# A change to a kernel

A Trainium2 kernel in raw Bass. Each change is traced through the code before it is run; then its result is given, and at the end why.

## The inputs

From the reference program:

~~~python
D_MODEL = 1024
BATCH = 1
SEQ = 512
DEPTH = 1
DEC_BATCH = 8
DEC_SEQ = 8
PAST_LEN = 512
PAGE_SIZE = 128
NSA_HEADS = 8
NSA_KV_HEADS = 2
NSA_GROUP = NSA_HEADS // NSA_KV_HEADS
HEAD_DIM = 64
CMP_LEN = 32
CMP_STRIDE = 16
CMP_HIDDEN = 4 * HEAD_DIM
SEL_BLOCK = 64
SEL_TOP = 16
WINDOW = 512
WIN_Q_BLOCK = 128
SEL_Q_BLOCK = 64
DN_HEADS = 8
DN_HEAD_DIM = 64
CONV_W = 4
DN_CHUNK = 64
NUM_BUCKETS = 32
MAX_DISTANCE = 128
N_GROUPS = 4
EXPERTS_PER_GROUP = 8
N_EXPERTS = N_GROUPS * EXPERTS_PER_GROUP
TOP_K_IN_GROUP = 2
D_EXPERT = D_MODEL // 4
EPS = 1e-6
NEG_INF = -1e30
F32 = jnp.float32
NSA_Q_DIM = NSA_HEADS * HEAD_DIM
NSA_KV_DIM = NSA_KV_HEADS * HEAD_DIM
DN_DIM = DN_HEADS * DN_HEAD_DIM
DN_CONV_DIM = 3 * DN_DIM
MIX_WIDTH = NSA_Q_DIM + DN_DIM
IN_SPLITS = (NSA_Q_DIM, NSA_KV_DIM, NSA_KV_DIM, NSA_KV_DIM, NSA_KV_DIM, NSA_KV_DIM, NSA_KV_DIM,
             3 * NSA_HEADS, DN_CONV_DIM, DN_HEADS, DN_HEADS, DN_DIM)
IN_DIM = sum(IN_SPLITS)
~~~

The reference program's inputs, by name, type and shape:

~~~text
x_prompt: float32 [1, 512, 1024]
x_sample: float32 [8, 8, 1024]
cache_cmp_k: float32 [1, 40, 128, 2, 64]
cache_cmp_v: float32 [1, 40, 128, 2, 64]
cache_sel_k: float32 [1, 40, 128, 2, 64]
cache_sel_v: float32 [1, 40, 128, 2, 64]
cache_win_k: float32 [1, 8, 512, 2, 64]
cache_win_v: float32 [1, 8, 512, 2, 64]
state_delta: float32 [1, 8, 8, 64, 64]
state_conv: float32 [1, 8, 3, 1536]
page_table: int32 [8, 4]
c_prompt: float32 [1, 1024]
c_sample: float32 [8, 1024]
rel_bias: float32 [32, 8]
w_ada: float32 [1, 1024, 6144]
b_ada: float32 [1, 6144]
norm_mix_g: float32 [1, 1024]
norm_ffn_g: float32 [1, 1024]
w_in: float32 [1, 1024, 3368]
cmp_pos_k: float32 [1, 32, 64]
cmp_w1_k: float32 [1, 2048, 256]
cmp_w2_k: float32 [1, 256, 64]
cmp_pos_v: float32 [1, 32, 64]
cmp_w1_v: float32 [1, 2048, 256]
cmp_w2_v: float32 [1, 256, 64]
conv_w: float32 [1, 4, 1536]
dn_a_log: float32 [1, 8]
dn_dt_bias: float32 [1, 8]
dn_norm_g: float32 [1, 64]
w_out: float32 [1, 1024, 1024]
router_group_w: float32 [1, 1024, 4]
router_group_b: float32 [1, 4]
router_expert_w: float32 [1, 1024, 32]
router_expert_b: float32 [1, 32]
expert_w_gate: float32 [1, 32, 1024, 256]
expert_w_up: float32 [1, 32, 1024, 256]
expert_w_down: float32 [1, 32, 256, 1024]
final_norm_g: float32 [1024]
~~~

## The kernel

This version passes the check below. Parts that the changes do not touch are left out, as marked.

~~~python
from contextlib import ExitStack
import math
import numpy as np
import concourse.bass as bass
from concourse import mybir
F32 = mybir.dt.float32
I32 = mybir.dt.int32
ALU = mybir.AluOpType
ACT = mybir.ActivationFunctionType
AX = mybir.AxisListType.X
P = 128
D = 1024
KD = D // P
SEQ = 512
NB = 8
TS = 8
NTOK = SEQ + NB * TS
TILES = 5
PT = SEQ // P
# ... lines 20 to 22 left out
PAGES = PAST // PAGE
NPOOL = NB * PAGES * 5 // 4
H = 8
KV = 2
G = H // KV
# ... lines 28 to 30 left out
NCMP = (SEQ - CMP_LEN) // CMP_STRIDE + 1
assert NCMP == (LS - CMP_LEN) // CMP_STRIDE + 1
CMP_HIDDEN = 256
BUCKETS = 32
# ... lines 35 to 37 left out
CW = 4
NE = 32
# ... lines 40 to 43 left out
NEG = -1e30
SCALE = HD ** -0.5
IN_DIM = 3368
Q0, KV0, GL0, QKV0, BETA0, GATE0 = 0, 512, 1280, 1304, 2840, 2856
ZA = QKV0 - KV0
ZB = IN_DIM - BETA0
ZW = ZA + ZB
Z_GL, Z_B, Z_A, Z_DG = 768, ZA, ZA + 8, ZA + 16
NSEQ = NB + 1
RB_C = 519
RB_W = 1040
STRIP = 896
VAR = [0] * PT + [1]
ROWS = [P] * PT + [NB * TS]
def bucket_edges():
    half = BUCKETS // 2
    edges, last = [], -1
    for n in range(RB_C + 1):
        b = n if n < half else min(BUCKETS - 1, half + int(math.log(n / half) / math.log(MAXDIST / half) * half + 1e-9))
        if b != last:
            assert b == last + 1
            edges.append(n)
            last = b
    assert len(edges) == BUCKETS
    return edges
class Chain:
    def __init__(self, eng, sem):
        self.eng, self.sem, self.n = eng, sem, 0
    def __call__(self, ins):
        self.n += 1
        ins.then_inc(self.sem, 1)
        self.eng.wait_ge(self.sem, self.n)
class Bufs:
    pass
def spread_rows(eng, m, dst, first, n, done):
    eng.dma_start(dst[:, 0].rearrange("p a d -> p (a d)"), m.mod_dram.ap()[0, first * D:(first + n) * D].partition_broadcast(P)).then_inc(done, 16)
    for b in range(NB):
        eng.dma_start(dst[b * TS:(b + 1) * TS, 1].rearrange("p a d -> p (a d)"),
                      m.mod_dram.ap()[1 + b, first * D:(first + n) * D].partition_broadcast(TS)).then_inc(done, 16)
SPREAD_DMAS = 1 + NB
# ... lines 84 to 96 stand in the diff
    edges = bucket_edges()
    WA = 2 * D
    WB = 4 * D
    HALF = NTOK // 2
    groups = [(KV0, ZA // 2, False), (KV0 + ZA // 2, ZA // 2, False), (BETA0, ZB, False),
              (QKV0, 512, True), (QKV0 + 512, 512, True), (QKV0 + 1024, 512, True), (Q0, 512, True)]
    QG = 6
    slot_dmas = [[], [], []]
    for g in range(len(groups)):
        slot_dmas[g % 3].append(KD * KV if g == QG else 1)
    units = []
    for g, (c, w, chan) in enumerate(groups):
        for i in range(4 if chan else TILES):
            units.append((g, i))
    last_unit = [max(n for n, u in enumerate(units) if u[0] == g) + 1 for g in range(len(groups))]
# ... lines 112 to 120 stand in the diff
            return ctx.enter_context(nc.sbuf_tensor(name, shape, F32))
        wring = tb("wring", [P, 3, KD, ZB])
        hT = tb("hT", [P, KD, NTOK])
        x_last = tb("x_last", [P, D])
        spare = m.raw[:, 1]
        small = tb("small", [P, CONVD])
# ... lines 127 to 129 left out
        cT = tb("cT", [P, KD, NSEQ])
        vecT = tb("vecT", [P, 3 * KD])
        modT = tb("modT", [P, 2, KD, NSEQ])
        ssq = tb("ssq", [P, 3, TILES])
        rbT = tb("rbT", [H, BUCKETS])
        hist = small[0:NB * (CW - 1), :]
        convw = small[32:32 + CW, :]
# ... lines 137 to 148 stand in the diff
        block = ctx.enter_context(nc.Block())
# ... lines 150 to 156 stand in the diff
                else:
                    ch = (g - 3) * 4 + i
                    copy(m.xc[:, ch, CW - 1:CW - 1 + HALF], PS[:, b, 0:HALF])
                    copy(m.xc[:, ch, CW - 1 + HALF:CW - 1 + SEQ], PS[:, b + 1, 0:SEQ - HALF])
                    copy(m.xc[:, ch, CW - 1 + SEQ:].rearrange("p (b j) -> p b j", j=TS + CW - 1)[:, :, CW - 1:],
                         PS[:, b + 1, SEQ - HALF:HALF].rearrange("p (b j) -> p b j", j=TS)).then_inc(done, 1)
            else:
                r = ROWS[i]
                o = (0, ZA // 2, ZA)[g]
                dst = m.z[0:r, i, o:o + w]
                if i == PT:
                    copy(dst[:, 0:w // 2], PS[0:r, b, 0:w // 2])
                    copy(dst[:, w // 2:], PS[r:2 * r, b, 0:w // 2]).then_inc(done, 1)
                    return
                src = PS[0:r, b, 0:w] if w <= 512 else PS[0:r, b:b + 2, 0:w // 2]
# ... lines 172 to 186 stand in the diff
                    sp.wait_ge(z_ps, last_unit[g - 3])
                if g == QG:
                    for k in range(KD):
                        for v in range(KV):
                            sp.dma_start(wring[:, g % 3, k, 0:512].rearrange("p (g v d) -> p g v d", v=KV, g=G)[:, :, v],
                                         wv[:, k, v * G * HD:(v + 1) * G * HD].rearrange("p (g d) -> p g d", g=G)).then_inc(w_in[g % 3], 16)
                else:
# ... lines 194 to 211 stand in the diff
                sp.dma_start(gain2[strip(j), :], t["norm_ffn_g"][0, j * 512:(j + 1) * 512].partition_broadcast(NSEQ)).then_inc(bb_in, 16)
            rest(0)
            rest(1)
            weights(3)
            rest(2)
            rest(3)
            weights(4)
            rest(4)
            rest(5)
            weights(5)
            rest(6)
            rest(7)
            weights(6)
            sp.wait_ge(b_ps, KD)
            sp.wait_ge(pt_in, 16)
            load_pages(nc, sp, 0, NB // 2, m, t["cache_cmp_v"], raw[1], m.raw_in[1])
            sp.wait_ge(b_ok, 6)
            for j in range(4):
                sp.dma_start(m.mod_dram.ap()[:, WA:].rearrange("s (q j n) -> j s q n", j=4, n=512)[j], rowsB[strip(j)]).then_inc(b_out, 16)
# ... lines 231 to 233 left out
        def _(pool):
            link = Chain(pool, pchain)
            link(nc.gpsimd.memset(m.ident[:], 0.0))
            nc.gpsimd.affine_select(out=m.ident[:], in_=m.ident[:], compare_op=ALU.not_equal, fill=1.0, base=0,
                                    pattern=[[-1, P]], channel_multiplier=1).then_inc(ident_ok, 1)
# ... lines 239 to 258 left out
            for c in range(2):
                link(nc.gpsimd.tensor_copy(m.chunk[:, c, :].rearrange("p (a j) -> p a j", j=HD),
                                           m.same[:, 0, c * HD:(c + 1) * HD].unsqueeze(1).to_broadcast([P, 2, HD])))
# ... lines 262 to 269 left out
                link(nc.gpsimd.affine_select(out=u, in_=u, compare_op=ALU.is_ge, fill=0.0, base=2 * w - 1 if l else 0,
                                             pattern=[[2 * w, nb], [0, 2], [0, w]], channel_multiplier=-1))
            for c in range(2):
                r = slice(c * HD, (c + 1) * HD)
                link(nc.gpsimd.tensor_copy(m.levelC[r], level[r, :, r]))
                link(nc.gpsimd.tensor_copy(m.upincC[r], m.upinc[r, :, r]))
# ... lines 276 to 282 stand in the diff
            pool.dma_start(m.rb_rep.ap()[0:P, :], rows[0].partition_broadcast(P)).then_inc(rb_out, 16)
            pool.dma_start(m.rb_rep.ap()[P:P + TS, :], rows[1].partition_broadcast(TS)).then_inc(rb_out, 16)
            pool.wait_ge(b_ps, KD - 1)
            pool.wait_ge(pt_in, 16)
            load_pages(nc, pool, 0, NB, m, t["cache_cmp_k"], raw[0], m.raw_in[0])
            pool.wait_ge(rb_out, 48)
        @block.scalar
        def _(act):
            act.dma_start(crow[0:1, :], t["c_prompt"]).then_inc(c_in, 16)
            act.dma_start(crow[1:NSEQ, :], t["c_sample"]).then_inc(c_in, 16)
            with nc.allow_non_contiguous_dma(reason="256 words, transposed"):
                act.dma_start(rbT[:, :], t["rel_bias"].rearrange("b h -> h b")).then_inc(rb_in, 16)
            act.dma_start(vecs[0:2 * KD, :], t["b_ada"][0, 0:WA].rearrange("(k p) -> k p", p=P)).then_inc(v_in, 16)
# ... lines 296 to 321 stand in the diff
                    evacuate(act, n, nc.scalar.copy, z_a)
                    if n == LAST_A:
                        act.wait_ge(b_ps, KD)
                        act.wait_ge(pt_in, 16)
                        load_pages(nc, act, NB - 2, NB, m, t["cache_cmp_v"], raw[1], m.raw_in[1])
# ... lines 327 to 389 stand in the diff
                    for j in range(4):
                        V.tensor_tensor(rowsB[strip(j)], PS[strip(j), 6:8, :], rowsB[strip(j)], ALU.add).then_inc(b_ok, 1)
                    dve.wait_ge(b_ok, 4)
                    for j in range(2):
                        V.scalar_tensor_tensor(out=rowsB[strip(j), 1, :], in0=rowsB[strip(j), 1, :], scalar=1.0, in1=gain2[strip(j), :],
                                               op0=ALU.add, op1=ALU.mult).then_inc(b_ok, 1)
        @block.tensor
        def _(pe):
            MM = nc.tensor.matmul
# ... lines 399 to 437 stand in the diff
                    pe.wait_ge(hist_ok, 13)
                for q in range(8):
# ... lines 440 to 455 stand in the diff
                        last = MM(PS[:, b + 1, 0:HALF], lhs, hT[:, k, HALF:NTOK], **s)
                    else:
                        r = ROWS[i]
                        lhs = hT[:, k, i * P:i * P + r]
                        if i == PT:
                            MM(PS[0:r, b, 0:w // 2], lhs, wring[:, g % 3, k, 0:w // 2], **s)
                            last = MM(PS[r:2 * r, b, 0:w // 2], lhs, wring[:, g % 3, k, w // 2:w], **s)
                        elif w <= 512:
                            last = MM(PS[0:r, b, 0:w], lhs, wring[:, g % 3, k, 0:w], **s)
                        else:
# ... lines 466 to 479 stand in the diff
NHC = CMP_HIDDEN // P
LP = CMP_LEN // 2
NPAIR = PAST // 2
assert (NCMP - 1) * CMP_STRIDE + CMP_LEN <= PAST
SEL_K, WIN_K = 0, 1
NCOL = NSEQ * NCMP
OCT = CMP_STRIDE // 2
NOCT = NPAIR // OCT
HCOL = NSEQ * NOCT
XS = CW - 1 + SEQ
XW = XS + NB * (TS + CW - 1)
def keep_busy(nc, bank, lhs, rhs, count):
    for _ in range(count):
        nc.tensor.matmul(bank, lhs, rhs, start=True, stop=True)
def load_pages(nc, eng, first, last, m, pool_rows, dst, done):
    with nc.Fori(first, last, engines=[eng.engine]) as b:
        for pg in range(PAGES):
            page = eng.value_load(m.pt[0:1, bass.ds(b * PAGES + pg, 1)], min_val=0, max_val=NPOOL - 1)
            eng.dma_start(dst[:, bass.ds(b * PAGES + pg, 1), :].rearrange("p o n -> p (o n)"),
                          pool_rows[0, bass.ds(page, 1)].rearrange("o p k d -> (o p) (k d)")).then_inc(done, 16)
def load_page_pairs(nc, eng, first, last, m, pools, dsts, done):
    with nc.Fori(first, last, engines=[eng.engine]) as b:
        for pg in range(PAGES):
            page = eng.value_load(m.pt[0:1, bass.ds(b * PAGES + pg, 1)], min_val=0, max_val=NPOOL - 1)
            for pool_rows, dst in zip(pools, dsts):
                eng.dma_start(dst[:, bass.ds(b * PAGES + pg, 1), :].rearrange("p o n -> p (o n)"),
                              pool_rows[0, bass.ds(page, 1)].rearrange("o p k d -> (o p) (k d)")).then_inc(done, 16)
def stage_middle(nc, m, sb, sem, t, outs):
    PS = m.PS
# ... lines 509 to 516 left out
    w_in, p_in, w2_in = [sem(f"c_w_in{s}") for s in range(2)], sem("c_p_in"), sem("c_w2_in")
# ... lines 518 to 523 left out
    nh = NSEQ * (CW - 1)
# ... lines 525 to 529 left out
    with ExitStack() as ctx:
        def tb(name, shape):
            return ctx.enter_context(nc.sbuf_tensor(name, shape, F32))
        acc = tb("acc", [P, 2, XW])
        sq = tb("sq", [P, 2, NPAD])
# ... lines 535 to 560 left out
        def _(sp):
# ... lines 562 to 581 left out
        def _(pool):
# ... lines 583 to 585 left out
            flat = sel.rearrange("p c n -> p (c n)")
# ... lines 587 to 626 left out
        def _(act):
# ... lines 628 to 698 left out
        def _(dve):
# ... lines 700 to 778 left out
        def _(pe):
            MM = nc.tensor.matmul
            def turn_pages(s):
                for n in range(NU):
# ... lines 783 to 788 left out
                    for j in range(4):
                        src = m.z[:, j, s * P:(s + 1) * P] if n == 0 else raw[s][:, (n - 1) * PAGES + j, :]
# ... lines 791 to 800 left out
            def norms(c):
# ... lines 802 to 808 left out
                lhs = selT[:, c // 4, (c % 4) * P:(c % 4 + 1) * P]
# ... lines 810 to 883 left out
def stage_delta(nc, m, sb, sem, t, outs):
    PS = m.PS
    ss_in = sem("ss_in")
    chain, pchain = sem("d_chain"), sem("d_pchain")
    sp_ok, cn_ok, a_ps, b_ps, c_ps = [sem("d_" + x) for x in ("sp_ok", "cn_ok", "a_ps", "b_ps", "c_ps")]
# ... lines 889 to 891 left out
    ws_ps, v_ok, sk_ps, so_ps, s_ok, o_ok, zero_ok = [sem("d_" + x) for x in ("ws_ps", "v_ok", "sk_ps", "so_ps", "s_ok", "o_ok", "zero_ok")]
# ... lines 893 to 914 left out
    bank = lambda i, h: 2 * (i % 2) + h
    half = [slice(0, C), slice(C, P)]
    with ExitStack() as ctx:
        def tb(name, shape):
            return ctx.enter_context(nc.sbuf_tensor(name, shape, F32))
# ... lines 920 to 953 left out
        def _(sp):
# ... lines 955 to 969 left out
        def _(pool):
# ... lines 971 to 1025 left out
        def _(act):
# ... lines 1027 to 1125 left out
        def _(dve):
# ... lines 1127 to 1275 left out
        def _(pe):
# ... lines 1277 to 1328 left out
            def turn(i, l):
                if l:
                    pe.wait_ge(lt_ok, lv(i, l, 1))
                else:
                    pe.wait_ge(y0_ok, i + 1)
                    if i >= 2:
                        pe.wait_ge(lt_ok, lv(i - 2, LAST[i - 2], 1))
                for e in range(2):
                    for x in range(2):
                        last = nc.tensor.transpose(PS[:, bank(i, e), col(x)], Y[:, i % 4, e * HW + x * P:e * HW + (x + 1) * P], m.ident[:, :])
                    last.then_inc(tt_ps, 1)
# ... lines 1340 to 1379 left out
            pair = lambda mm: S[:, mm].rearrange("p e v -> p (e v)")
# ... lines 1381 to 1494 left out
def stage_attention(nc, m, sb, sem, t, outs):
    PS = m.PS
# ... lines 1497 to 1538 left out
    at = lambda p: pieces.index(p)
    last_of = lambda u: at(turn_pieces(u)[-1])
    with ExitStack() as ctx:
        def tb(name, shape):
            return ctx.enter_context(nc.sbuf_tensor(name, shape, F32))
        strip = m.late[:, 0:H * STRIP].rearrange("p (h n) -> p h n", h=H)
# ... lines 1545 to 1565 left out
        def _(sp):
# ... lines 1567 to 1595 left out
        def _(pool):
# ... lines 1597 to 1599 left out
            for v in range(KV):
                q = Qs[rows[v], :, v * G * TS:(v + 1) * G * TS].rearrange("p b (g t) -> p b g t", g=G)
                src = m.qT[rows[v], :, SEQ:].rearrange("p g (b t) -> p b g t", t=TS)
# ... lines 1603 to 1606 left out
            for u in range(NU):
# ... lines 1608 to 1611 left out
                of = gateS[:, a, br:br + 1] if kind == "s" else by_head[:, g::G] if kind == "p" else by_head
# ... lines 1613 to 1619 left out
        def _(act):
# ... lines 1621 to 1635 left out
            def take_turned(u):
                kind, br, a, g = units[u]
                for piece in turn_pieces(u):
                    n, x = at(piece), piece[2]
                    b = PS[:, 4 + n % 2, :]
                    act.wait_ge(pt_ps, n + 1)
                    if u >= 2:
                        act.wait_ge(o_ps, u - 1)
                    if kind == "p":
                        k = KV * P * min(2, a + 1 - 2 * x)
                        nc.scalar.copy(pT(u)[:, x * 4 * P:x * 4 * P + k], b[:, 0:k]).then_inc(pt_a, 1)
                    elif kind == "c":
                        nc.scalar.copy(pT(u)[0:NCMP, x * 4 * P:(x + 1) * 4 * P], b[0:NCMP, :]).then_inc(pt_a, 1)
                    elif br == CMP:
                        nc.scalar.copy(pT(u)[0:NCMP, 0:P], b[0:NCMP, 0:P]).then_inc(pt_a, 1)
                    elif x == 0:
                        nc.scalar.copy(pT(u)[:, 0:4 * P], b).then_inc(pt_a, 1)
                    else:
                        nc.scalar.copy(pT(u)[0:TS, 4 * P:5 * P], b[0:TS, 0:P]).then_inc(pt_a, 1)
# ... lines 1655 to 1674 left out
        def _(dve):
# ... lines 1676 to 1694 left out
            def scores(u):
# ... lines 1696 to 1700 left out
                dst = prob(u)
                c = SEQ - P - a * P
                cmp_keys = lambda base: slice(base + CMP_LEN - 1, base + CMP_LEN + CMP_STRIDE * (NCMP - 1), CMP_STRIDE)
                if kind == "p":
                    if br == SEL and g == 0:
                        dve.wait_ge(strip_in[a if a == 0 else a + 1], 16)
                    src, b, top = PS[:, b0:b0 + 2, 0:w], strip[:, g::G, c:c + w], mx[:, x, 0:KV]
                elif kind == "c":
# ... lines 1709 to 1711 left out
                    src, b, top = PS[:, b0:b0 + 2, 0:G * NCMP].rearrange("p v (g n) -> p v g n", g=G), four(strip[:, :, cmp_keys(c)]), mx[:, x, :]
                else:
                    if u == key_units[0] - 1:
                        dve.wait_ge(bias_in, 16 * 4 * H)
                    src = PS[:, b0:b0 + 2, :].rearrange("p b n -> p (b n)")[:, 0:w]
# ... lines 1717 to 1769 left out
        def _(pe):
# ... lines 1771 to 1774 left out
            def keys(s):
                for piece in key_pieces(s):
# ... lines 1777 to 1786 left out
                    else:
                        for j in range(4):
                            src = m.z[:, j, zc:zc + P] if kind == "kp" else m.pages[:, (SEL_K, WIN_K)[br - 1], (2 * units[u][2] + r) * PAGES + j, :]
# ... lines 1790 to 1821 left out
            def turn(u):
                kind, br, a, g = units[u]
                pe.wait_ge(n_ok, u + 1)
                for piece in turn_pieces(u):
                    n, x = at(piece), piece[2]
                    free(n)
                    bank = PS[:, 4 + n % 2, :]
                    if kind == "p":
                        for j in range(2 * x, min(2 * x + 2, a + 1)):
                            for v in range(KV):
                                q = 2 * (j - 2 * x) + v
                                last = nc.tensor.transpose(bank[:, q * P:(q + 1) * P], prob(u)[:, v, j * P:(j + 1) * P], m.ident[:, :])
                    elif kind == "c":
                        for h in range(G):
                            last = nc.tensor.transpose(bank[0:NCMP, h * P:(h + 1) * P], prob(u)[:, x * G + h, :], m.ident[:, :])
                    elif br == CMP:
                        last = nc.tensor.transpose(bank[0:NCMP, 0:P], prob(u), m.ident[:, :])
                    elif x == 0:
                        for j in range(4):
                            last = nc.tensor.transpose(bank[:, j * P:(j + 1) * P], prob(u)[:, j * P:(j + 1) * P], m.ident[:, :])
                    else:
                        last = nc.tensor.transpose(bank[0:TS, 0:P], prob(u)[:, PAST:LS], m.ident[:, :])
                    last.then_inc(pt_ps, 1)
# ... lines 1845 to 1890 left out
TOPK = 2
NOV = TOPK * NTOK // (T + 1)
NT = NE + NOV
RING = 6
# ... lines 1895 to 1898 left out
ORDER = [x for e in range(NE) for x in [("over", o) for o in range(NOV) if BEFORE[o] == e] + [("base", e)]]
# ... lines 1900 to 1913 left out
def stage_moe(nc, m, sb, sem, t, outs):
    PS = m.PS
    XR = 3
    x_in = [sem(f"r_x_in{i}") for i in range(TILES)]
# ... lines 1918 to 1925 left out
    diag_ok, f_ps, a_ok, sq, rt, o_ok, out_done = [sem("f_" + x) for x in ("diag_ok", "f_ps", "a_ok", "sq", "rt", "o_ok", "out_done")]
# ... lines 1927 to 1929 left out
    with ExitStack() as ctx:
        def tb(name, shape, dt=F32):
            return ctx.enter_context(nc.sbuf_tensor(name, shape, dt))
# ... lines 1933 to 1938 left out
        hT = m.aux[:, 0:2 * D].rearrange("p (s k n) -> p s k n", s=2, n=P)
# ... lines 1940 to 1942 left out
        diag = m.aux[:, 0:TOPK * TILES * P].rearrange("p (c i n) -> p c i n", c=TOPK, n=P)
# ... lines 1944 to 1947 left out
        fg, junk = end[:, 2 * D:3 * D], end[:, 5 * D:6 * D]
# ... lines 1949 to 1951 left out
        spare = m.mixT[:, :, :].rearrange("p c n -> p (c n)")
# ... lines 1953 to 1959 left out
        ssq = tb("ssq_r", [P, 3, TILES])
# ... lines 1961 to 1966 left out
        down, own, cst, emp = tb("down", [P, NE]), tb("own", [P, NE]), tb("cst", [P, NE]), tb("emp", [P, NE])
# ... lines 1968 to 1982 left out
        def _(sp):
            def load_base(n):
                e, done = ORDER[n][1], bw_in[n % RING]
# ... lines 1986 to 2093 left out
            def turn_rows(j):
                r = ROWS[j]
                pe.wait_ge(h_ok, j + 1)
                if j:
                    pe.wait_ge(hT_ok, j)
                for k in range(KD):
                    last = nc.tensor.transpose(PS[:, 4 + k // 4, (k % 4) * P:(k % 4) * P + r], h2[0:r, j, k * P:(k + 1) * P], m.ident[0:r, 0:r])
                last.then_inc(hT_ps, 1)
# ... lines 2102 to 2130 left out
            def turn(n):
                if n >= 2:
                    pe.wait_ge(t_ok, n - 1)
                pe.wait_ge(r_in[n % XR], 16 * (n // XR + 1))
                for c in range(KD):
                    last = nc.tensor.transpose(PS[:, n % 2, c * T:(c + 1) * T], xr[:, n % XR, c * P:(c + 1) * P], m.ident[R, R])
                last.then_inc(t_ps, 1)
# ... lines 2138 to 2430 left out
def build(nc, ins, outs):
    t = ins
    with ExitStack() as ctx:
        def sb(name, shape, dt=F32):
            return ctx.enter_context(nc.sbuf_tensor(name, shape, dt))
        held = []
        def sem(name):
            held.append(nc.alloc_semaphore(name))
            return held[-1]
# ... lines 2440 to 2445 left out
        m.PS = ctx.enter_context(nc.psum_tensor("PS", [P, 8, 512], F32))
# ... lines 2447 to 2450 left out
        m.ident = sb("ident", [P, P])
        m.ones = sb("ones", [P, P])
        m.before = sb("before", [P, P])
        m.eps = sb("eps", [P, 3])
# ... lines 2455 to 2460 left out
        m.pt = sb("pt", [1, NB * PAGES], I32)
# ... lines 2462 to 2466 left out
        with ExitStack() as att:
            m.z = att.enter_context(nc.sbuf_tensor("z", [P, TILES, ZW], F32))
            m.qT = att.enter_context(nc.sbuf_tensor("qT", [P, G, NTOK], F32))
            m.kcT = att.enter_context(nc.sbuf_tensor("kcT", [P, NSEQ * NCMP], F32))
            with ExitStack() as dn:
                m.same = dn.enter_context(nc.sbuf_tensor("same", [P, 2, P], F32))
# ... lines 2473 to 2479 left out
                m.convwT = dn.enter_context(nc.sbuf_tensor("convwT", [P, 12, CW], F32))
                m.xc = dn.enter_context(nc.sbuf_tensor("xc", [P, 12, CW - 1 + SEQ + NB * (TS + CW - 1)], F32))
# ... lines 2482 to 2492 left out
            m.V = att.enter_context(nc.sbuf_tensor("V", [P, 2, NB * PAGES, P], F32))
            m.Vn = att.enter_context(nc.sbuf_tensor("Vn", [TS, 2, NB, P], F32))
            m.biasS = att.enter_context(nc.sbuf_tensor("biasS", [P, 2, LS], F32))
            m.pages = att.enter_context(nc.sbuf_tensor("pages", [P, 2, NB * PAGES, P], F32))
# ... lines 2497 to 2524 left out
~~~

## The check

Each version is built for the chip and then run in the instruction-level simulator with its race detector on. The run must end, and the outputs must be finite and agree with the reference within bounds. A version can fail by a data race, a semaphore race, a deadlock, NaN or inf, wrong values, a read of memory that it has not written, or a refusal by the build. The simulator fills memory that was never written with NaN and refuses most reads of bytes that still belong to an earlier tile.

## Change 1, to the kernel above

~~~diff
--- before.py
+++ after.py
@@ -84,13 +84,14 @@
 def stage_front(nc, m, sb, sem, t, outs):
     PS = m.PS
     c_in, v_in, rb_in = sem("c_in"), sem("v_in"), sem("rb_in")
-    a_in = [sem(f"a_in{k}") for k in range(KD)]
+    a_in = [[sem(f"a_in{c}_{q}") for q in range(KD // 2)] for c in range(2)]
     b_in, bb_in = [sem(f"b_in{k}") for k in range(2)], sem("bb_in")
     ident_ok, const, silu_ok, cT_ps, cT_ok, v_ps, v_ok = sem("ident_ok"), sem("const"), sem("silu_ok"), sem("cT_ps"), sem("cT_ok"), sem("v_ps"), sem("v_ok")
     a_ps, row_v, row_a, modT_ps, modT_ok, b_ps, b_ok, b_out = [sem("m_" + x) for x in ("a_ps", "row_v", "row_a", "modT_ps", "modT_ok", "b_ps", "b_ok", "b_out")]
     rb_ok, rb_out, pchain, masks = sem("rb_ok"), sem("rb_out"), sem("m_pchain"), sem("masks")
-    x_in, sq, rt, rc, xn_ok, xT_ps, hT_a, hT_v = [sem(f"x_in{i}") for i in range(TILES)], sem("sq"), sem("rt"), sem("rc"), sem("xn_ok"), sem("xT_ps"), sem("hT_a"), sem("hT_v")
-    w_in = [sem(f"w_in{i}") for i in range(3)]
+    x_in, sq, rt, rc, dg_ok, xT_ps, hT_a, hT_v = [sem(f"x_in{i}") for i in range(TILES)], sem("sq"), sem("rt"), sem("rc"), sem("dg_ok"), sem("xT_ps"), sem("hT_a"), sem("hT_v")
+    hx_a, hx_v, by_ok = sem("hx_a"), sem("hx_v"), sem("by_ok")
+    w_in, w0_in = [sem(f"w_in{i}") for i in range(3)], sem("w0_in")
     z_ps, z_v, z_a, dch = sem("z_ps"), sem("z_v"), sem("z_a"), sem("p_dch")
     pt_in = sem("pt_in")
     hist_in, hist_ps, hist_ok = sem("hist_in"), sem("hist_ps"), sem("hist_ok")
@@ -112,9 +113,12 @@
     own = ["v" if n % 2 else "a" for n in range(len(units))]
     before = lambda n, e: sum(o == e for o in own[:n + 1])
     LAST_A = max(n for n, u in enumerate(units) if u[0] != QG and own[n] == "a")
-    HIST_AFTER = 1
-    REST_AFTER = [4 + 3 * k for k in range(KD)]
+    bank_of = lambda n: n if n < TILES else 2 * ((n - TILES) % 3)
+    BIAS_AFTER = TILES
+    REST_AFTER = [5, 8, 11, 14, 17, 20, 23, 25]
     ROWS_AFTER = REST_AFTER[-1] + 2
+    KC = KD // 2
+    WC = KC * P
     strip = lambda j: slice(32 * j, 32 * j + NSEQ)
     with ExitStack() as ctx:
         def tb(name, shape):
@@ -137,12 +141,15 @@
         crow = small[64:64 + NSEQ, 0:D]
         vecs = small[96:96 + 3 * KD, 0:P]
         flat = lambda a: a[:, :, :].rearrange("p a b -> p (a b)")
-        junk = flat(hT)[:, 0:D]
-        rowsA = flat(hT)[0:NSEQ, D:D + WA]
         mix = flat(m.mixT)
+        junk = mix[:, 0:D]
+        rowsA = [mix[32:32 + NSEQ, (1 + c) * D:(2 + c) * D] for c in range(2)]
+        diag = flat(m.qT)[:, 0:TILES * P].rearrange("p (i n) -> p i n", n=P)
         rrow = mix[0:H, D:D + 2 * RB_W].rearrange("p (v w) -> p v w", v=2)
         rowsB = mix[:, D + 2 * RB_W:2 * D + 2 * RB_W].rearrange("p (q n) -> p q n", q=2)
-        homes = [flat(m.xc)[:, k * WA:(k + 1) * WA] for k in range(3)] + [flat(m.z)[:, k * WA:(k + 1) * WA] for k in range(3)] + [spare[:, k * WA:(k + 1) * WA] for k in range(2)]
+        pair = lambda a, q: a[:, q * 4 * WC:(q + 1) * 4 * WC].rearrange("p (k w n) -> p k w n", k=2, w=2)
+        homes = [[pair(spare, 0), pair(spare, 1), pair(flat(m.xc), 0), pair(flat(m.xc), 1)],
+                 [pair(flat(m.xc), 2), pair(flat(m.z), 0), pair(flat(m.z), 1), pair(flat(m.z), 2)]]
         slotB = [m.raw[:, 0], spare]
         xt = lambda i: m.raw[:, 0, i * D:(i + 1) * D] if i < PT else x_last[:, :]
         raw = [m.raw[:, s].rearrange("p (j n) -> p j n", n=P) for s in range(2)]
@@ -150,7 +157,7 @@
         def evacuate(eng, n, copy, done):
             g, i = units[n]
             c, w, chan = groups[g]
-            b = 2 * (n % 3)
+            b = bank_of(n)
             if chan:
                 if g == QG:
                     copy(m.qT[:, i, :].rearrange("p (b n) -> p b n", b=2), PS[:, b:b + 2, 0:HALF]).then_inc(done, 1)
@@ -172,15 +179,18 @@
                 if w > 512:
                     dst = dst.rearrange("p (b n) -> p b n", b=2)
                 copy(dst, src).then_inc(done, 1)
-        BANK = [0, 1, 2, 3, 4, 1, 3, 5]
         @block.sync
         def _(sp):
             for i in range(PT):
                 sp.dma_start(xt(i), t["x_prompt"][0, i * P:(i + 1) * P, :]).then_inc(x_in[i], 16)
             sp.dma_start(x_last[0:NB * TS, :], t["x_sample"].rearrange("b j d -> (b j) d")).then_inc(x_in[PT], 16)
-            for k in range(KD):
-                sp.dma_start(homes[k], t["w_ada"][0, k * P:(k + 1) * P, 0:WA]).then_inc(a_in[k], 16)
             wv = t["w_in"][0].rearrange("(k p) n -> p k n", p=P)
+            def first_columns(c):
+                for k in range(KD):
+                    sp.dma_start(homes[c][k // 2][:, k % 2], t["w_ada"][0, k * P:(k + 1) * P, 0:WA].rearrange("p (w n) -> p w n", w=2)[:, :, c * WC:(c + 1) * WC]).then_inc(a_in[c][k // 2], 16)
+            def first_weights(c, done):
+                w = groups[0][1]
+                sp.dma_start(wring[:, 0, c * KC:(c + 1) * KC, 0:w], wv[:, c * KC:(c + 1) * KC, KV0:KV0 + w]).then_inc(done, 16)
             def weights(g):
                 c, w, chan = groups[g]
                 if g >= 3:
@@ -194,18 +204,21 @@
                     sp.dma_start(wring[:, g % 3, :, 0:w], wv[:, :, c:c + w]).then_inc(w_in[g % 3], 16)
             def rest(k):
                 if k == 0:
-                    sp.wait_ge(xT_ps, KD + 1)
+                    sp.wait_ge(xT_ps, TILES)
                 elif k == 1:
                     sp.wait_ge(a_ps, KD)
                 else:
                     sp.wait_ge(b_ps, k - 1)
                 sp.dma_start(slotB[k % 2], t["w_ada"][0, k * P:(k + 1) * P, WA:]).then_inc(b_in[k % 2], 16)
-            sp.dma_start(m.pt[:, :], t["page_table"].rearrange("b p -> (b p)").unsqueeze(0)).then_inc(pt_in, 16)
-            weights(0)
+            first_columns(0)
+            first_weights(0, w0_in)
+            first_columns(1)
+            first_weights(1, w_in[0])
+            sp.dma_start(hist, t["state_conv"][0].rearrange("b j c -> (b j) c")).then_inc(hist_in, 16)
+            sp.dma_start(convw, t["conv_w"][0]).then_inc(hist_in, 16)
             weights(1)
             weights(2)
-            sp.dma_start(hist, t["state_conv"][0].rearrange("b j c -> (b j) c")).then_inc(hist_in, 16)
-            sp.dma_start(convw, t["conv_w"][0]).then_inc(hist_in, 16)
+            sp.dma_start(m.pt[:, :], t["page_table"].rearrange("b p -> (b p)").unsqueeze(0)).then_inc(pt_in, 16)
             for j in range(4):
                 sp.dma_start(rowsB[strip(j)], t["b_ada"][0, WA:].rearrange("(q j n) -> j q n", j=4, n=512)[j].partition_broadcast(NSEQ)).then_inc(bb_in, 16)
             for j in range(2):
@@ -276,7 +289,7 @@
                 link(nc.gpsimd.tensor_copy(m.upnegC[r], upneg[r, :, r]))
                 link(nc.gpsimd.tensor_copy(m.identC[r], m.ident[r, r]))
             pool.wait_ge(rb_ok, 2 * (BUCKETS + 1) + 1)
-            pool.wait_ge(z_ps, 1)
+            pool.wait_ge(z_ps, 2 * TILES)
             pool.dma_start(m.rb_dram.ap().rearrange("v h w -> h v w"), rrow[:, :, :]).then_inc(rb_out, 16)
             pool.wait_ge(rb_out, 16)
             rows = m.rb_dram.ap().rearrange("v h w -> v (h w)")
@@ -296,26 +309,31 @@
             act.dma_start(vecs[2 * KD:3 * KD, :], t["norm_mix_g"][0].rearrange("(k p) -> k p", p=P)).then_inc(v_in, 16)
             act.wait_ge(c_in, 32)
             nc.scalar.activation(crow, crow, ACT.Silu).then_inc(silu_ok, 1)
-            act.wait_ge(dch, 1)
-            for i in range(TILES):
+            act.wait_ge(const, 1)
+            def root_mean(i):
                 r = ROWS[i]
                 act.wait_ge(x_in[i], 16)
                 nc.scalar.activation(junk[0:r, :], xt(i)[0:r], ACT.Square, accum_out=ssq[0:r, 0, i:i + 1]).then_inc(sq, 1)
                 act.wait_ge(sq, i + 1)
-            act.wait_ge(const, 1)
-            nc.scalar.activation(ssq[:, 1, :], ssq[:, 0, :], ACT.Sqrt, scale=1.0 / D, bias=m.eps[:, 0:1]).then_inc(rt, 1)
-            act.wait_ge(rc, 1)
-            for i in range(TILES):
-                r = ROWS[i]
-                nc.scalar.activation(xt(i)[0:r], xt(i)[0:r], ACT.Copy, scale=ssq[0:r, 2, i:i + 1]).then_inc(xn_ok, 1)
-            act.wait_ge(a_ps, KD)
-            for j in range(2, 4):
-                nc.scalar.copy(rowsA[:, j * 512:(j + 1) * 512], PS[strip(j), 6, :]).then_inc(row_a, 1)
-            act.wait_ge(modT_ok, 2)
-            for k in range(0, KD, 2):
-                act.wait_ge(xT_ps, k + 1 if k < 5 else k + 2)
-                nc.scalar.activation(hT[:, k, 0:SEQ], PS[:, BANK[k], :], ACT.Identity, scale=modT[:, 1, k, 0:1], bias=modT[:, 0, k, 0:1]).then_inc(hT_a, 1)
-            act.wait_ge(dch, 3)
+                nc.scalar.activation(ssq[0:r, 1, i:i + 1], ssq[0:r, 0, i:i + 1], ACT.Sqrt, scale=1.0 / D, bias=m.eps[0:r, 0:1]).then_inc(rt, 1)
+            def take_turned(i):
+                act.wait_ge(xT_ps, i + 1)
+                src = PS[:, 2 * (i % 2) + 1, 0:KC * ROWS[i]]
+                nc.scalar.copy(hT[:, KC:KD, i * P:i * P + ROWS[i]], src.rearrange("p (k n) -> p k n", k=KC)).then_inc(hx_a, 1)
+            root_mean(0)
+            for i in range(1, TILES):
+                root_mean(i)
+                take_turned(i - 1)
+            take_turned(PT)
+            for c in range(2):
+                act.wait_ge(a_ps, (c + 1) * KD)
+                for j in range(2, 4):
+                    nc.scalar.copy(rowsA[c][:, j * 256:(j + 1) * 256], PS[strip(j), 5, c * 256:(c + 1) * 256]).then_inc(row_a, 1)
+                act.wait_ge(modT_ok, 2 * c + 2)
+                act.wait_ge(hx_v, TILES)
+                for k in range(c * KC, (c + 1) * KC, 2):
+                    nc.scalar.activation(hT[:, k, 0:SEQ], hT[:, k, 0:SEQ], ACT.Identity, scale=modT[:, 1, k, 0:1], bias=modT[:, 0, k, 0:1]).then_inc(hT_a, 1)
+            act.wait_ge(dch, 1)
             for n, (g, i) in enumerate(units):
                 if own[n] == "a":
                     act.wait_ge(z_ps, n + 1)
@@ -327,63 +345,78 @@
         @block.vector
         def _(dve):
             V = nc.vector
-            V.memset(ssq[:, 0, :], 1.0).then_inc(dch, 1)
             dve.wait_ge(cT_ps, 1)
-            V.tensor_copy(cT[:, :, :], PS[:, 7, 0:KD * NSEQ].rearrange("p (k s) -> p k s", s=NSEQ)).then_inc(cT_ok, 1)
+            V.tensor_copy(cT[:, :, :], PS[:, 6, 0:KD * NSEQ].rearrange("p (k s) -> p k s", s=NSEQ)).then_inc(cT_ok, 1)
+            dve.wait_ge(ident_ok, 1)
+            def scaled_identity(i):
+                r = ROWS[i]
+                dve.wait_ge(rt, i + 1)
+                V.reciprocal(ssq[0:r, 2, i:i + 1], ssq[0:r, 1, i:i + 1]).then_inc(rc, 1)
+                dve.wait_ge(rc, i + 1)
+                V.tensor_scalar(diag[0:r, i, 0:r], m.ident[0:r, 0:r], ssq[0:r, 2, i:i + 1], None, ALU.mult).then_inc(dg_ok, 1)
+            def take_turned(i):
+                dve.wait_ge(xT_ps, i + 1)
+                src = PS[:, 2 * (i % 2), 0:KC * ROWS[i]]
+                V.tensor_copy(hT[:, 0:KC, i * P:i * P + ROWS[i]], src.rearrange("p (k n) -> p k n", k=KC)).then_inc(hx_v, 1)
+            scaled_identity(0)
+            for i in range(1, TILES):
+                scaled_identity(i)
+                take_turned(i - 1)
+            take_turned(PT)
             dve.wait_ge(v_ps, 1)
-            V.tensor_copy(vecT[:, :], PS[:, 4, 0:3 * KD]).then_inc(v_ok, 1)
-            dve.wait_ge(rb_in, 16)
-            bias = Chain(dve, rb_ok)
-            for v in range(2):
-                bias(V.memset(rrow[:, v, :], NEG))
-                for b in range(BUCKETS):
-                    lo = edges[b]
-                    hi = edges[b + 1] if b + 1 < BUCKETS else RB_C + 1
-                    a, z = RB_C - hi + 1, RB_C - lo + 1
-                    V.tensor_copy(rrow[:, v, a:z], rbT[:, b:b + 1].to_broadcast([H, z - a])).then_inc(rb_ok, 1)
-                bias.n += BUCKETS
-                dve.wait_ge(rb_ok, bias.n)
-            bias(V.memset(rrow[:, 1, 0:RB_C - SEQ + 1], NEG))
-            dve.wait_ge(rt, 1)
-            V.reciprocal(ssq[:, 2, :], ssq[:, 1, :]).then_inc(rc, 1)
-            dve.wait_ge(a_ps, KD)
-            for j in range(2):
-                V.tensor_copy(rowsA[:, j * 512:(j + 1) * 512], PS[strip(j), 6, :]).then_inc(row_v, 1)
-            dve.wait_ge(modT_ps, 1)
+            V.tensor_copy(vecT[:, :], PS[:, 6, 256:256 + 3 * KD]).then_inc(v_ok, 1)
             dve.wait_ge(v_ok, 1)
-            both = modT[:, :, :, :].rearrange("p w k s -> p (w k) s")
-            V.tensor_tensor(both, PS[:, 7, 128:128 + 2 * KD * NSEQ].rearrange("p (k s) -> p k s", s=NSEQ),
-                            vecT[:, 0:2 * KD].unsqueeze(2).to_broadcast([P, 2 * KD, NSEQ]), ALU.add).then_inc(modT_ok, 1)
-            dve.wait_ge(modT_ok, 1)
-            V.scalar_tensor_tensor(out=modT[:, 1], in0=modT[:, 1], scalar=1.0, in1=vecT[:, 2 * KD:].unsqueeze(2).to_broadcast([P, KD, NSEQ]),
-                                   op0=ALU.add, op1=ALU.mult).then_inc(modT_ok, 1)
-            dve.wait_ge(modT_ok, 2)
             def prompt(k):
-                dve.wait_ge(xT_ps, k + 1 if k < 5 else k + 2)
-                V.tensor_scalar(hT[:, k, 0:SEQ], PS[:, BANK[k], :], modT[:, 1, k, 0:1], modT[:, 0, k, 0:1], ALU.mult, ALU.add).then_inc(hT_v, 1)
-            prompt(1)
-            prompt(3)
-            dve.wait_ge(xT_ps, 6)
-            by_b = hT[:, :, SEQ:].rearrange("p k (b j) -> p k b j", j=TS)
-            of = lambda w: modT[:, w, :, 1:].unsqueeze(3).to_broadcast([P, KD, NB, TS])
-            V.tensor_tensor(by_b, PS[:, 5, :].rearrange("p (k b j) -> p k b j", k=KD, j=TS), of(1), ALU.mult).then_inc(dch, 1)
-            dve.wait_ge(dch, 2)
-            V.tensor_tensor(by_b, by_b, of(0), ALU.add).then_inc(hT_v, 1)
-            prompt(5)
-            prompt(7)
+                V.tensor_scalar(hT[:, k, 0:SEQ], hT[:, k, 0:SEQ], modT[:, 1, k, 0:1], modT[:, 0, k, 0:1], ALU.mult, ALU.add).then_inc(hT_v, 1)
+            for c in range(2):
+                ks = slice(c * KC, (c + 1) * KC)
+                dve.wait_ge(a_ps, (c + 1) * KD)
+                for j in range(2):
+                    V.tensor_copy(rowsA[c][:, j * 256:(j + 1) * 256], PS[strip(j), 5, c * 256:(c + 1) * 256]).then_inc(row_v, 1)
+                dve.wait_ge(modT_ps, c + 1)
+                V.tensor_tensor(modT[:, :, ks, :], PS[:, 7, c * P:c * P + 2 * KC * NSEQ].rearrange("p (w k s) -> p w k s", w=2, s=NSEQ),
+                                vecT[:, 0:2 * KD].rearrange("p (w k) -> p w k", w=2)[:, :, ks].unsqueeze(3).to_broadcast([P, 2, KC, NSEQ]), ALU.add).then_inc(modT_ok, 1)
+                dve.wait_ge(modT_ok, 2 * c + 1)
+                V.scalar_tensor_tensor(out=modT[:, 1, ks], in0=modT[:, 1, ks], scalar=1.0, in1=vecT[:, 2 * KD:][:, ks].unsqueeze(2).to_broadcast([P, KC, NSEQ]),
+                                       op0=ALU.add, op1=ALU.mult).then_inc(modT_ok, 1)
+                dve.wait_ge(modT_ok, 2 * c + 2)
+                dve.wait_ge(hx_v, TILES)
+                dve.wait_ge(hx_a, TILES)
+                prompt(c * KC + 1)
+                prompt(c * KC + 3)
+                by_b = hT[:, ks, SEQ:].rearrange("p k (b j) -> p k b j", j=TS)
+                of = lambda w: modT[:, w, ks, 1:].unsqueeze(3).to_broadcast([P, KC, NB, TS])
+                V.tensor_tensor(by_b, by_b, of(1), ALU.mult).then_inc(by_ok, 1)
+                dve.wait_ge(by_ok, c + 1)
+                V.tensor_tensor(by_b, by_b, of(0), ALU.add).then_inc(hT_v, 1)
             V.memset(m.z[:, PT, :], 0.0)
             V.memset(m.xc[:, :, 0:CW - 1], 0.0).then_inc(dch, 1)
-            dve.wait_ge(dch, 3)
+            dve.wait_ge(dch, 1)
+            def bias_rows():
+                dve.wait_ge(rb_in, 16)
+                bias = Chain(dve, rb_ok)
+                for v in range(2):
+                    bias(V.memset(rrow[:, v, :], NEG))
+                    for b in range(BUCKETS):
+                        lo = edges[b]
+                        hi = edges[b + 1] if b + 1 < BUCKETS else RB_C + 1
+                        a, z = RB_C - hi + 1, RB_C - lo + 1
+                        V.tensor_copy(rrow[:, v, a:z], rbT[:, b:b + 1].to_broadcast([H, z - a])).then_inc(rb_ok, 1)
+                    bias.n += BUCKETS
+                    dve.wait_ge(rb_ok, bias.n)
+                bias(V.memset(rrow[:, 1, 0:RB_C - SEQ + 1], NEG))
             dve.wait_ge(hist_ps, 1)
             nh = NB * (CW - 1)
             for c in range(12):
                 V.tensor_copy(m.xc[:, c, CW - 1 + SEQ:].rearrange("p (b j) -> p b j", j=TS + CW - 1)[:, :, 0:CW - 1],
                               PS[:, 6, c * nh:(c + 1) * nh].rearrange("p (b j) -> p b j", j=CW - 1)).then_inc(hist_ok, 1)
-            V.tensor_copy(m.convwT[:, :, :], PS[:, 7, 0:12 * CW].rearrange("p (c j) -> p c j", j=CW)).then_inc(hist_ok, 1)
+            V.tensor_copy(m.convwT[:, :, :], PS[:, 6, 288:288 + 12 * CW].rearrange("p (c j) -> p c j", j=CW)).then_inc(hist_ok, 1)
             for n, (g, i) in enumerate(units):
                 if own[n] == "v":
                     dve.wait_ge(z_ps, n + 1)
                     evacuate(dve, n, V.tensor_copy, z_v)
+                if n == BIAS_AFTER:
+                    bias_rows()
                 if n == ROWS_AFTER:
                     dve.wait_ge(bb_in, 96)
                     dve.wait_ge(b_ps, KD)
@@ -399,39 +432,75 @@
             pe.wait_ge(silu_ok, 1)
             pe.wait_ge(ident_ok, 1)
             for k in range(KD):
-                last = nc.tensor.transpose(PS[:, 7, k * NSEQ:(k + 1) * NSEQ], crow[:, k * P:(k + 1) * P], m.ident[64:64 + NSEQ, 64:64 + NSEQ])
+                last = nc.tensor.transpose(PS[:, 6, k * NSEQ:(k + 1) * NSEQ], crow[:, k * P:(k + 1) * P], m.ident[64:64 + NSEQ, 64:64 + NSEQ])
             last.then_inc(cT_ps, 1)
-            pe.wait_ge(v_in, 32)
-            nc.tensor.transpose(PS[:, 4, 0:3 * KD], vecs, m.ident[96:96 + 3 * KD, 96:96 + 3 * KD]).then_inc(v_ps, 1)
+            def turn(i):
+                r = ROWS[i]
+                pe.wait_ge(dg_ok, i + 1)
+                if i >= 2:
+                    pe.wait_ge(hx_a, i - 1)
+                    pe.wait_ge(hx_v, i - 1)
+                for k in range(KD):
+                    dst = PS[:, 2 * (i % 2) + k // KC, k % KC * r:(k % KC + 1) * r]
+                    last = MM(dst, xt(i)[0:r, k * P:(k + 1) * P], diag[0:r, i, 0:r], start=True, stop=True)
+                last.then_inc(xT_ps, 1)
+            def first_rows(c, q):
+                pe.wait_ge(a_in[c][q], 32)
+                for x in range(2):
+                    k = 2 * q + x
+                    for j in range(4):
+                        last = MM(PS[strip(j), 5, c * 256:(c + 1) * 256], cT[:, k, :], homes[c][q][:, x, j // 2, j % 2 * 256:(j % 2 + 1) * 256], start=(k == 0), stop=(k == KD - 1))
+                    last.then_inc(a_ps, 1)
+            def turn_rows(c):
+                pe.wait_ge(row_v, 2 * (c + 1))
+                pe.wait_ge(row_a, 2 * (c + 1))
+                for q in range(2 * KC):
+                    last = nc.tensor.transpose(PS[:, 7, c * P + q * NSEQ:c * P + (q + 1) * NSEQ], rowsA[c][:, q * P:(q + 1) * P], m.ident[32:32 + NSEQ, 32:32 + NSEQ])
+                last.then_inc(modT_ps, 1)
+            def first_products(i, c):
+                r, w = ROWS[i], groups[0][1]
+                for k in range(c * KC, (c + 1) * KC):
+                    s = dict(start=(k == 0), stop=(k == KD - 1))
+                    if i == 0:
+                        pe.wait_ge(*((hT_v, 3 * c + 1 + k % KC // 2) if k % 2 else (hT_a, k // 2 + 1)))
+                    elif i == PT and k == c * KC:
+                        pe.wait_ge(hT_v, 3 * (c + 1))
+                    lhs = hT[:, k, i * P:i * P + r]
+                    if i == PT:
+                        MM(PS[0:r, i, 0:w // 2], lhs, wring[:, 0, k, 0:w // 2], **s)
+                        last = MM(PS[r:2 * r, i, 0:w // 2], lhs, wring[:, 0, k, w // 2:w], **s)
+                    else:
+                        last = MM(PS[0:r, i, 0:w], lhs, wring[:, 0, k, 0:w], **s)
+                if c:
+                    last.then_inc(z_ps, 1)
+            for i in range(TILES):
+                turn(i)
+                if i == 0:
+                    pe.wait_ge(v_in, 32)
+                    nc.tensor.transpose(PS[:, 6, 256:256 + 3 * KD], vecs, m.ident[96:96 + 3 * KD, 96:96 + 3 * KD]).then_inc(v_ps, 1)
             pe.wait_ge(cT_ok, 1)
-            def first_rows(k):
-                pe.wait_ge(a_in[k], 16)
-                for j in range(4):
-                    last = MM(PS[strip(j), 6, :], cT[:, k, :], homes[k][:, j * 512:(j + 1) * 512], start=(k == 0), stop=(k == KD - 1))
-                last.then_inc(a_ps, 1)
-            def turn(k):
-                for i in range(PT):
-                    last = nc.tensor.transpose(PS[:, BANK[k], i * P:(i + 1) * P], xt(i)[:, k * P:(k + 1) * P], m.ident[:, :])
-                last.then_inc(xT_ps, 1)
-            for k in range(5):
-                first_rows(k)
-            pe.wait_ge(xn_ok, TILES)
+            for q in range(KD // 2):
+                first_rows(0, q)
+            turn_rows(0)
+            pe.wait_ge(w0_in, 16)
+            pe.wait_ge(hx_a, TILES)
+            pe.wait_ge(hx_v, TILES)
+            for i in range(TILES):
+                first_products(i, 0)
+                if i < KD // 2:
+                    first_rows(1, i)
+            turn_rows(1)
+            nh = NB * (CW - 1)
             pe.wait_ge(v_ok, 1)
-            for k in range(5):
-                turn(k)
-            for k in range(KD):
-                last = nc.tensor.transpose(PS[:, 5, k * NB * TS:(k + 1) * NB * TS], x_last[0:NB * TS, k * P:(k + 1) * P], m.ident[0:NB * TS, 0:NB * TS])
-            last.then_inc(xT_ps, 1)
-            for k in range(5, KD):
-                first_rows(k)
-            pe.wait_ge(row_v, 2)
-            pe.wait_ge(row_a, 2)
-            for q in range(2 * KD):
-                last = nc.tensor.transpose(PS[:, 7, 128 + q * NSEQ:128 + (q + 1) * NSEQ], rowsA[:, q * P:(q + 1) * P], m.ident[0:NSEQ, 0:NSEQ])
-            last.then_inc(modT_ps, 1)
-            for k in range(5, KD):
-                pe.wait_ge(hT_v, k - 4)
-                turn(k)
+            pe.wait_ge(hist_in, 32)
+            for c in range(12):
+                nc.tensor.transpose(PS[:, 6, c * nh:(c + 1) * nh], hist[:, c * P:(c + 1) * P], m.ident[0:nh, 0:nh])
+            for c in range(12):
+                last = nc.tensor.transpose(PS[:, 6, 288 + c * CW:288 + (c + 1) * CW], convw[:, c * P:(c + 1) * P], m.ident[32:32 + CW, 32:32 + CW])
+            last.then_inc(hist_ps, 1)
+            pe.wait_ge(w_in[0], 16)
+            for i in range(TILES):
+                first_products(i, 1)
             def rest_rows(k):
                 pe.wait_ge(b_in[k % 2], 16 * (k // 2 + 1))
                 if k == 0:
@@ -440,16 +509,16 @@
                     last = MM(PS[strip(q % 4), 6 + q // 4, :], cT[:, k, :], slotB[k % 2][:, q * 512:(q + 1) * 512], start=(k == 0), stop=(k == KD - 1))
                 last.then_inc(b_ps, 1)
             for n, (g, i) in enumerate(units):
+                if n < TILES:
+                    continue
                 c, w, chan = groups[g]
-                b = 2 * (n % 3)
+                b = bank_of(n)
                 if i == 0:
                     pe.wait_ge(w_in[g % 3], 16 * sum(slot_dmas[g % 3][:g // 3 + 1]))
-                if n >= 3:
-                    pe.wait_ge(z_v if own[n - 3] == "v" else z_a, before(n - 3, own[n - 3]))
+                for x in ((0, 1), (2, 3), (4,))[n - TILES] if n < TILES + 3 else (n - 3,):
+                    pe.wait_ge(z_v if own[x] == "v" else z_a, before(x, own[x]))
                 for k in range(KD):
                     s = dict(start=(k == 0), stop=(k == KD - 1))
-                    if n == 0:
-                        pe.wait_ge(*((hT_v, (0, 1, 0, 2, 0, 4, 0, 5)[k]) if k % 2 else (hT_a, k // 2 + 1)))
                     if chan:
                         lhs = wring[:, g % 3, k, i * P:(i + 1) * P]
                         MM(PS[:, b, 0:HALF], lhs, hT[:, k, 0:HALF], **s)
@@ -466,14 +535,6 @@
                             MM(PS[0:r, b, 0:w // 2], lhs, wring[:, g % 3, k, 0:w // 2], **s)
                             last = MM(PS[0:r, b + 1, 0:w // 2], lhs, wring[:, g % 3, k, w // 2:w], **s)
                 last.then_inc(z_ps, 1)
-                if n == HIST_AFTER:
-                    nh = NB * (CW - 1)
-                    pe.wait_ge(hist_in, 32)
-                    for c in range(12):
-                        nc.tensor.transpose(PS[:, 6, c * nh:(c + 1) * nh], hist[:, c * P:(c + 1) * P], m.ident[0:nh, 0:nh])
-                    for c in range(12):
-                        last = nc.tensor.transpose(PS[:, 7, c * CW:(c + 1) * CW], convw[:, c * P:(c + 1) * P], m.ident[32:32 + CW, 32:32 + CW])
-                    last.then_inc(hist_ps, 1)
                 if n in REST_AFTER:
                     rest_rows(REST_AFTER.index(n))
 NPAD = TILES * P
~~~

### Trace

1. The hunks in order.
 - Names: `a_in` becomes 2x4 semaphores; `xn_ok` becomes `dg_ok`; `hx_a`, `hx_v`, `by_ok`, `w0_in` are added.
 - Constants: `bank_of`, `BIAS_AFTER = 5`, new `REST_AFTER`, `KC = 4`, `WC = 512`.
 - Homes: `junk` and `rowsA` move to `mixT`, `diag` goes into `m.qT`, `homes` is split by column half `c`.
 - SP: halved loads of `w_ada` and of group 0 weights; `rest(0)` waits for `xT_ps` 5.
 - Pool: waits `z_ps` 10.
 - ScalarE: per-tile root mean, PSUM copies into `hT`, in-place modulation.
 - VectorE: `diag`, copies, per-half modulation, `bias_rows` moved to after unit 5.
 - TensorE: scaling matmuls into banks 0-3, `first_rows` in bank 5, `turn_rows` in bank 7, small transposes in bank 6, group 0 in banks 0-4.

2. Do the new homes fit and stay apart? `spare` holds NB*PAGES*128 = 4096 columns, two pairs of 2048. `m.xc` has 12*603 = 7236 and takes 6144. `m.z` has 5*1320 = 6600 and takes 6144. In `mix`, `junk` is columns 0-1023, `rowsA` is partitions 32-40 of 1024-3071, `rrow` is partitions 0-7 of 1024-3103, and `rowsB` starts at 3104. `rrow` and `rowsA` share columns but no partition. `diag` uses 640 of qT's 2304 columns. All are disjoint.

3. Who overwrites the homes? `rest(1)` writes `spare` after `a_ps` 8; only half 0 lives there, and 8 counts all its k. `rest(0)` writes `raw[:, 0]` after `xT_ps` 5, so every `turn` has read `xt`, and ScalarE's Square of each tile precedes it through `sq`, `rt`, `dg_ok`. The memsets of `m.z[:, PT]` (from column 5280, inside the last z pair) and of `m.xc` come after VectorE's `a_ps` 16. ScalarE's evacuations wait for `dch` 1. Closed.

4. Is the scaled transpose right? `MM(dst, xt(i)[0:r, k*P:...], diag[0:r, i, 0:r])` gives dst[d, n] = x[n, d] * rstd[n]. The diagonal block is fully written before `dg_ok`. For i = 0 banks 0,1 are used, i = 1 banks 2,3, i = 2 banks 0,1 after `hx_a` and `hx_v` reach 1; i = 4 waits for 3, the copies of tile 2. VectorE reads the even bank, ScalarE the odd one. With r = 64, 4*64 columns match `0:KC * ROWS[i]`. Every column of `hT` gets written. The removed `ssq` memset mattered to rows 64-127 of the last tile, now never read, since each access is `0:r`.

5. Can the startup loop lock? ScalarE runs root_mean(1) then take(0); VectorE runs scaled(1) then take(0); TensorE turn(1) needs `dg_ok` 2, turn(2) needs take(0). Each depends only on earlier items. VectorE's first wait, `cT_ps`, needs only Silu and the identity. No cycle.

6. First-row sums. `a_in[c][q]` gets two DMAs, and the wait is 32. Strip j takes homes w = j // 2, columns j%2*256, and lands in `rowsA[c]` column j*256, so q*P walks w then k. That equals the view `(w k s)` of bank 7 with 2*4*9 = 72 columns, inside the 128 between halves. Half 1's `start` at k = 0 clears flags over bank 5; half 0 was finished, and the Trainium skill's PSUM page says only bits are cleared, not data.

7. Does TensorE write bank 5 or 7 while it is read? Half 0's copies raise `row_v` 2 and `row_a` 2, awaited in `turn_rows(0)` before `first_rows(1, 0)`. `turn_rows(1)` writes bank 7 after `row_v` 4, raised by VectorE only after it passed `modT_ok` 2. Bank 6: the `vecs` transpose follows turn(0), hence `dg_ok` 1, which follows the cT copy on VectorE; the history waits for `v_ok`. `rest_rows(0)` keeps `hist_ok` 13, after all modT reads.

8. Counts for modulation. VectorE raises `hT_v` 1,2,3 for half 0 and 4,5,6 for half 1. k = 5 waits 3+1+0 = 4, k = 7 waits 5, the last tile waits 3 or 6. ScalarE raises `hT_a` 1..4 for k = 0,2,4,6, matching k // 2 + 1. ScalarE's in-place k = 4 reads its own copies without waiting on `hx_a`: is that ordered? `modT_ok` 4 comes from VectorE after it waited `hx_a` 5, so the edge exists. VectorE waits both counters, and `by_ok` orders its two sample passes.

9. Group 0 sums stay open from half 0 to half 1 in banks 0-4. Between them TensorE writes only banks 5, 6 and 7, so no flag of theirs is cleared. Bank 4's two halves sit in separate quadrants. `hx_a` and `hx_v` 5 precede them. `w0_in` and `w_in[0]` each get one DMA; group 3 waits for 32, and its load waits for `z_ps` 5.

10. Later units. n = 5 uses banks 0,1 after units 0,1; n = 6 banks 2,3 after 2,3; n = 7 banks 4,5 after 4, bank 5's readers being covered by `turn_rows(1)`; n = 8 waits unit 5. There are 15 + 16 = 31 units; REST ends at 25, ROWS at 27. SP: rest(5) needs n = 14, weights(5) needs z_ps 15, rest(6) n = 17, rest(7) n = 20, weights(6) z_ps 19, before use at 27. ScalarE at n = 26 waits `b_ps` 8, raised after unit 25. Pool's `z_ps` 10 feeds nothing that TensorE waits on here. No cycle.

11. `hist` (partitions 0-23) and `convw` (partitions 32-35) are now transposed back to back into bank 6, at columns 0-287 and 288-335; formerly they had banks 6 and 7. The skill's PSUM page warns that TensorE writes from different row tiles into one bank × quadrant collide on hardware. Both are issued by one engine; whether the check models this is not shown. It stays as a residual doubt.

12. Operands: VectorE takes one PSUM input in the modT addition, with three free dims as the earlier `by_b` had. Transposes of `rowsA` use `ident[32:41, 32:41]`, matching its start partition. Four semaphores are added; the total cannot be formed from the printed lines. Hidden Pool lines might use qT or mixT as scratch, and nothing printed shows that.

13. Weighing: no printed access is unordered across engines and every count matches. The riskiest new access is ScalarE's in-place pass over `hT`, closed by `modT_ok` 4 behind `dve.wait_ge(hx_a, TILES)`. The forecast is a pass, with the row-tile neighbours in bank 6 as the main doubt.

Verdict before the run: it passes the check (chance of passing: 77 in 100).

### Result

The version failed with a data race.

~~~text
PsumBankConflict: PSUM bank conflict (core 0): PE WRITE(PS) and the earlier PE WRITE(PS) both use PSUM bank 6, partitions 0-31, and nothing orders them: the earlier instruction is PE instruction #165 and engine PE is only synchronized with PE instructions through #137. PSUM collision: two Tensor Engine matmuls from different row tiles (stationary operands at SBUF partitions 0 and 32, tiling mode 32x128) write the same PSUM bank quadrant (partitions 0-127 and 0-127) without ordering. The PE array runs different row tiles of one tiling mode concurrently; on trn2 this is NRT error 1004 (PSUM_COLLISION) at 4 or more fp32 columns per matmul and silently wrong sums at 1-2 columns.
Prior Instruction I-1220 :  PE Matmult out=[dt.float32@PS_set+3336:[[4096, 128], [1, 24]]] in=[dt.float32@ident_set:[[128, 24], [1, 24]], dt.float32@small_set+1408:[[1536, 24], [1, 128]]] start_tensor_calc=True stop_tensor_calc=True is_transpose=True tile_size=(32, 128) tile_position=(0, 0) 
Current Instruction I-1221 :  PE Matmult out=[dt.float32@PS_set+3360:[[4096, 128], [1, 4]]] in=[dt.float32@ident_set+4128:[[128, 4], [1, 4]], dt.float32@small_set+49152:[[1536, 4], [1, 128]]] start_tensor_calc=True stop_tensor_calc=True is_transpose=True tile_size=(32, 128) tile_position=(32, 0) 
~~~

## Trying a fix

Step 11 found this fault. Its residual doubt is the message: I-1220 is the last `hist` transpose (row tile 0), I-1221 the first `convw` transpose (row tile 32), both in bank 6. The new `convw` destination `PS[:, 6, 288 + ...]` set it off; a completion wait must separate them.

~~~diff
--- before.py
+++ after.py
@@ -406,5 +406,5 @@
                     dve.wait_ge(rb_ok, bias.n)
                 bias(V.memset(rrow[:, 1, 0:RB_C - SEQ + 1], NEG))
-            dve.wait_ge(hist_ps, 1)
+            dve.wait_ge(hist_ps, 2)
             nh = NB * (CW - 1)
             for c in range(12):
@@ -495,5 +495,7 @@
             pe.wait_ge(hist_in, 32)
             for c in range(12):
-                nc.tensor.transpose(PS[:, 6, c * nh:(c + 1) * nh], hist[:, c * P:(c + 1) * P], m.ident[0:nh, 0:nh])
+                last = nc.tensor.transpose(PS[:, 6, c * nh:(c + 1) * nh], hist[:, c * P:(c + 1) * P], m.ident[0:nh, 0:nh])
+            last.then_inc(hist_ps, 1)
+            pe.wait_ge(hist_ps, 1)
             for c in range(12):
                 last = nc.tensor.transpose(PS[:, 6, 288 + c * CW:288 + (c + 1) * CW], convw[:, c * P:(c + 1) * P], m.ident[32:32 + CW, 32:32 + CW])
~~~

TensorE now waits for the last `hist` transpose before any `convw` transpose starts. VectorE waits for both increments, and the second follows TensorE's own wait, so the count neither races nor locks. The earlier row tiles 64, 96 and 0 in bank 6 are already separated by `dg_ok` and `v_ok`; bank 7 sees only row tile 32 before `hist_ok`. No semaphore or space is added. The main risk is a later fault that this one hid, perhaps in left-out Pool lines. Chance of passing: 85 in 100.

The patched version passed the check.

The run confirms that one completion wait between the two groups of transposes ends the conflict; the patched version was not run on a chip. It cures the fault and keeps both groups in bank 6. The overlap of `convw` with the tail of `hist` is given up. Another place to mend is the destination: bank 5 is free there, once `turn_rows(1)` has waited for `row_v` and `row_a` 4.

## Why change 1 failed

The deciding rule is in the message and in the Trainium skill's PSUM page: different row tiles may not access one bank at the same time, and software must order them. Queue order does not. Before change 1, `convw` went to bank 7 and `hist` to bank 6.

A chip would probably be harmed too: both transposes reach the width at which that page reports an error for such matmul writes (this pair on a chip: not run).

The trace in hindsight. Step 11 reached the exact pair, the bank and the right warning, then left it as "a residual doubt" because "whether the check models this is not shown". The check as printed names a data race and does not name a PSUM bank conflict, so that remark was true, but the page that the step cites asks software to order such writes, which was enough to count the pair as a fault. Step 13's "no printed access is unordered across engines" left out two row tiles of one engine. Step 7 shows the contrast: the other bank 6 users, at partitions 64 and 96, are separated by the `dg_ok` and `v_ok` waits.

Step 10 also misstates banks: group 1 is 396 wide, so units 5, 6 and 7 write only banks 0, 2 and 4. After the first rows, bank 5 is next used by unit 10, in the 528-wide group.

To carry over. When a change packs small transposes or other small matmuls into one PSUM bank, compare the start partitions of their stationary operands: different row tiles of one tiling mode that write the same 32-partition quadrant of the bank need a semaphore wait or an explicit drain between them, or separate banks, even on one queue with disjoint columns.
